# A change to a kernel

A Trainium2 kernel in Tile. Each change is traced through the code before it is run; then its result is given, and at the end why.

## The inputs

From the reference program:

~~~python
D_MODEL = 1024
BATCH = 1
SEQ = 256
DEPTH = 2
GRID_W = 64
CTX_LEN = 256
HEAD_DIM = 64
N_HEADS_A = 8
N_KV_A = 2
N_HEADS_B = 8
N_KV_B = 2
G_A = N_HEADS_A // N_KV_A
G_B = N_HEADS_B // N_KV_B
QA = N_HEADS_A * HEAD_DIM
KVA = N_KV_A * HEAD_DIM
QB = N_HEADS_B * HEAD_DIM
KVB = N_KV_B * HEAD_DIM
IN_PROJ_WIDTH = QA + 2 * KVA + QB + 2 * KVB
IN_SPLITS = (QA, QA + KVA, QA + 2 * KVA, QA + 2 * KVA + QB, QA + 2 * KVA + QB + KVB)
MIX_OUT_WIDTH = QA + QB
WINDOW = 128
Q_BLOCK = 128
ROPE_THETA = 10000.0
ATTN_SCALE = HEAD_DIM ** -0.5
CONV_WIDTH = 3
D_FF = 2816
N_EXPERTS = 8
TOP_K = 2
D_FF_EXPERT = 3584
N_ADA = 6
EPS = 1e-6
N_ATTN_LAYERS = (DEPTH + 1) // 2
N_CONV_LAYERS = DEPTH // 2
kernel_name = 'hybrid_dit_gqa_window_shortconv_moe'
_drawn_inputs = setup_inputs
def setup_inputs(seed: int = 0) -> dict:
    key = jax.random.key(seed)
    ks = jax.random.split(key, 25)
    f32 = jnp.float32
    D = D_MODEL
    NE, NO = N_ATTN_LAYERS, N_CONV_LAYERS
    def nrm(k, shape, scale):
        return jax.random.normal(k, shape, f32) * scale
    return {
        'x': nrm(ks[0], (BATCH, SEQ, D), 1.0),
        'c': nrm(ks[1], (BATCH, D), 1.0),
        'ctx': nrm(ks[2], (BATCH, CTX_LEN, D), 1.0),
        'c_ctx': nrm(ks[3], (D,), 1.0),
        'ada_w': nrm(ks[4], (DEPTH, D, N_ADA * D), 0.5 * D ** -0.5),
        'ada_b': nrm(ks[5], (DEPTH, N_ADA * D), 0.01),
        'norm1_g': 1.0 + nrm(ks[6], (DEPTH, D), 0.05),
        'norm2_g': 1.0 + nrm(ks[7], (DEPTH, D), 0.05),
        'attn_w_in': nrm(ks[8], (NE, D, IN_PROJ_WIDTH), D ** -0.5),
        'attn_w_out': nrm(ks[9], (NE, MIX_OUT_WIDTH, D), MIX_OUT_WIDTH ** -0.5),
        'qnorm_a': 1.0 + nrm(ks[10], (NE, HEAD_DIM), 0.05),
        'knorm_a': 1.0 + nrm(ks[11], (NE, HEAD_DIM), 0.05),
        'qnorm_b': 1.0 + nrm(ks[12], (NE, HEAD_DIM), 0.05),
        'knorm_b': 1.0 + nrm(ks[13], (NE, HEAD_DIM), 0.05),
        'sink_b': nrm(ks[14], (NE, N_HEADS_B), 0.5),
        'ffn_w_gate': nrm(ks[15], (NE, D, D_FF), D ** -0.5),
        'ffn_w_up': nrm(ks[16], (NE, D, D_FF), D ** -0.5),
        'ffn_w_down': nrm(ks[17], (NE, D_FF, D), D_FF ** -0.5),
        'conv_w_in': nrm(ks[18], (NO, D, 3 * D), D ** -0.5),
        'conv_w': nrm(ks[19], (NO, CONV_WIDTH, D), CONV_WIDTH ** -0.5),
        'conv_w_out': nrm(ks[20], (NO, D, D), D ** -0.5),
        'router_w': nrm(ks[21], (NO, D, N_EXPERTS), D ** -0.5),
        'moe_w_gate': nrm(ks[22], (NO, N_EXPERTS, D, D_FF_EXPERT), D ** -0.5),
        'moe_w_up': nrm(ks[23], (NO, N_EXPERTS, D, D_FF_EXPERT), D ** -0.5),
        'moe_w_down': nrm(ks[24], (NO, N_EXPERTS, D_FF_EXPERT, D), D_FF_EXPERT ** -0.5),
    }
def setup_inputs(seed=0):
    import zlib
    import numpy as np
    out = dict(_drawn_inputs(seed))
    spreads = {}
    factors = {'qnorm_a': 8.0, 'knorm_a': 8.0, 'qnorm_b': 8.0, 'knorm_b': 8.0, 'sink_b': 8.0}
    for name, (base, spread) in spreads.items():
        noise = np.random.default_rng([zlib.crc32(name.encode()), seed]).standard_normal(out[name].shape)
        drawn = base * np.exp(spread * noise) if base else spread * noise
        out[name] = jnp.asarray(drawn.astype(out[name].dtype))
    for name, factor in factors.items():
        out[name] = (out[name] * factor).astype(out[name].dtype)
    return out
~~~

## The kernel

This version passes the check below. Parts that the changes do not touch are left out, as marked.

~~~python
from contextlib import ExitStack
import numpy as np
import concourse.bass as bass
import concourse.tile as tile
from concourse import mybir
F32 = mybir.dt.float32
F32R = mybir.dt.float32r
I32 = mybir.dt.int32
AF = mybir.ActivationFunctionType
OP = mybir.AluOpType
AX = mybir.AxisListType
D = 1024
KD = D // 128
S = 256
NT = S // 128
NE = 8
FC = 512
NFC = 3584 // FC
NG = 2816 // 256
EPS = 1e-6
NEG = -1e30
V_C, V_CC, V_N1, V_N2, V_AB, V_CW, V_R = 0, 1, (2, 4), (3, 5), (6, 12), 18, 21
C_TRI, C_M0, C_M1, C_IO, C_COS, C_SIN, C_NSIN, C_LT8, C_END = (0, 128, 256, 384, 512, 576, 640, 704, 768)
def trunk(ctx, tc, i, out, dbg=None):
# ... lines 25 to 27 left out
    def pool(name, bufs, space=None, side="left"):
        kw = {"space": space} if space else {"side": side}
        return tc.tile_pool(name=name, bufs=bufs, reuse_waits="tile", **kw)
    PS = bass.MemoryType.PSUM
    const = ctx.enter_context(pool("const", 1))
    small = ctx.enter_context(pool("small", 2))
    raw1 = ctx.enter_context(pool("raw1", 5))
    cur = {}
    def acc():
        return cur["acc"].tile([128, 512], F32, name="acc")
    def pm():
        return cur["pm"].tile([128, 512], F32, name="pm")
    def dump(name, ap):
        if name in dbg:
            sp.dma_start(dbg[name], ap)
    raws = [(raw1, 5)]
    turn = [0]
    def load(src, n=2048):
        order = [p for p, b in raws for _ in range(b)]
        p = order[turn[0] % len(order)]
        turn[0] += 1
        t = p.tile([128, 2048], F32, name="raw")
        sp.dma_start(t[:, :n], src)
        return t
    def parts(r, p):
        hi = p.tile([128, 1024], F32R, name="hi")
        lo = p.tile([128, 1024], F32R, name="lo")
        act.activation(hi, r, AF.Copy)
        dve.tensor_sub(lo, r, hi.bitcast(F32))
        return hi, lo
# ... lines 58 to 70 left out
    LEAD = 7
    FIRST = 4 + 3 * NG + 16
    extra = {}
    ready, at, used = {}, [0, None], [0]
    def feed(upto):
        while at[0] <= min(upto, 2 * len(order) - 1):
            u, h = divmod(at[0], 2)
            if h == 0:
                if u in extra:
                    at[1] = extra.pop(u)()
                    sp.dma_start(at[1], order[u])
                else:
                    at[1] = load(order[u])
            ready[at[0]] = parts(at[1][:, h * 1024:(h + 1) * 1024], cur["early"] if at[0] < 4 else cur["split"])
            at[0] += 1
    def take(lead=LEAD):
        feed(used[0] + lead)
        used[0] += 1
        return ready.pop(used[0] - 1)
    vec = const.tile([128, 29, 8], F32, name="vec")
    cid = const.tile([128, 130], F32, name="cid")
    cst = const.tile([128, C_END], F32, name="cst")
    x = const.tile([128, NT, D], F32, name="x")
    ident, sel = cid[:, 0:128], cid[:, 128:130]
    iota = cst[:, C_IO:C_IO + 128]
    epsd = const.tile([128, 1], F32, name="epsd")
    eps64 = const.tile([128, 1], F32, name="eps64")
    one = const.tile([128, 1], F32, name="one")
    spad = const.tile([128, KD, 32], F32, name="spad")
    ada = [const.tile([128, 6, KD, 2], F32, name=f"ada{l}") for l in range(2)]
    amod = {(l, n): const.tile([128, KD, 2], F32, name=f"amod{l}{n}") for l in range(2) for n in range(2)}
    def modulate(l, n, ks=slice(0, KD)):
        w = ks.stop - ks.start
        g = vec[:, (V_N1 if n == 0 else V_N2)[l], ks]
        r = 1 if l else 2
        dve.scalar_tensor_tensor(amod[l, n][:, ks, 0:r], ada[l][:, 3 * n + 1, ks, 0:r], 1.0,
                                 g[:, :, None].to_broadcast([128, w, r]), op0=OP.add, op1=OP.mult)
    pending = [(8 + 4 * (w - 2) + j, 0, w, j) for w in range(2, 6) for j in range(4)]
    pending += [(24 + 4 * w + j, 1, w, j) for w in range(6) for j in range(4)]
    def ada_sum(raw, ps):
        raw = raw.rearrange("p (k c) -> p k c", k=KD)
        for h in range(2):
            for q in range(4):
                kk = h * 4 + q
                pe.matmul(ps[q * 32:(q + 1) * 32, 0:256], spad[:, kk, :], raw[:, kk, :],
                          start=(h == 0), stop=(h == 1), tile_position=(0, q * 32))
    def ada_copy(ps):
        sb = small.tile([128, 256], F32, name="adasb")
        act.copy(sb, ps[:, 0:256])
        return sb
    def ada_turn(ps, sb):
        for m in range(2):
            pe.matmul(ps[:, 2 * m:2 * m + 2], sb[:, m * 128:(m + 1) * 128], sel, start=True, stop=True)
    def ada_add(ps, l, ws, k0):
        if len(ws) == 2:
            dst, bias = ada[l][:, ws[0]:ws[1] + 1, k0, :], vec[:, V_AB[l] + ws[0]:V_AB[l] + ws[1] + 1, k0]
        else:
            dst, bias = ada[l][:, ws[0], k0:k0 + 2, :], vec[:, V_AB[l] + ws[0], k0:k0 + 2]
        dve.tensor_add(dst, ps[:, 0:4].rearrange("p (m r) -> p m r", m=2), bias[:, :, None].to_broadcast([128, 2, 2]))
    class Unit:
        def __init__(self, n=0):
            self.idx, self.l, self.w, self.j = pending.pop(n)
            self.raw = load(i["ada_w"][self.idx])
        def sum(self, ps):
            self.ps = ps
            ada_sum(self.raw, ps)
        def copy(self):
            self.sb = ada_copy(self.ps)
        def turn(self):
            ada_turn(self.ps, self.sb)
        def finish(self):
            self.turn()
            self.add()
        def add(self):
            ada_add(self.ps, self.l, (self.w,), 2 * self.j)
            if self.j == 3 and self.w in (1, 4):
                modulate(self.l, (self.w - 1) // 3)
    quick = {}
    def ada_vector():
        idx, l, w, j = pending.pop(0)
        raw = load(i["ada_w"][idx]).rearrange("p (k c) -> p k c", k=KD)
        if j == 0:
            quick["a"] = ph.tile([128, 4, 256], F32, name="adav", bufs=1)
        a = quick["a"][:, j]
        dve.tensor_scalar(a, raw[:, 0], spad[:, 0, 0:1], None, op0=OP.mult)
        for k in range(1, KD):
            dve.scalar_tensor_tensor(a, raw[:, k], spad[:, k, 0:1], a, op0=OP.mult, op1=OP.add)
        quick["n"] = (l, w, j + 1)
    def ada_vector_turn():
        l, w, n = quick["n"]
        ps = pm()
        for m in range(2 * n):
            c = slice((m % 2) * 128, (m % 2) * 128 + 128)
            pe.matmul(ps[:, m:m + 1], quick["a"][:, m // 2, c], one, start=True, stop=True)
        dve.tensor_add(ada[l][:, w, 0:2 * n, 0], ps[:, 0:2 * n], vec[:, V_AB[l] + w, 0:2 * n])
        if w in (1, 4):
            modulate(l, (w - 1) // 3)
    def gate_rows(l, w, hs=(0, 1), g=None):
        g = g or cur["gate"].tile([128, D], F32, name="g")
        for h in hs:
            ps = pm()
            for k in range(4):
                pe.transpose(ps[:, k * 128:(k + 1) * 128],
                             ada[l][:, w, 4 * h + k, 0:1].to_broadcast([128, 128]), ident)
            act.copy(g[:, h * 512:(h + 1) * 512], ps)
        return g
    def root(st, ss):
        if ss.shape[1] == 2:
            dve.tensor_add(ss[:, 0:1], ss[:, 0:1], ss[:, 1:2])
        act.activation(st, ss[:, 0:1], AF.Sqrt, bias=epsd, scale=1.0 / D)
        dve.reciprocal(st, st)
    def halves(w):
        return [[p[:, 512 * h:512 * h + 512] for h in range(2)] for p in w]
    def mac(ps, hh, hl, wh, wl, first, last):
        for j, p in enumerate(ps):
            pe.matmul(p, hh, wh[j], start=first, stop=False)
        for j, p in enumerate(ps):
            pe.matmul(p, hh, wl[j], start=False, stop=False)
        for j, p in enumerate(ps):
            pe.matmul(p, hl, wh[j], start=False, stop=last)
# ... lines 191 to 195 left out
    xT = pX.enter_context(pool("xt", 1)).tile([128, KD, 512], F32, name="xT")
    vv = att.tile([128, 4, 256], F32, name="vv")
    rows = att.tile([128, 264], F32, name="rows")
    T1 = att.tile([128, NT, 4, 2, 32], F32, name="T1")
    T2 = att.tile([128, NT, 4, 2, 32], F32, name="T2")
    rq = att.tile([128, NT, 16], F32, name="rq")
    nsk = att.tile([128, 8], F32, name="nsk")
# ... lines 203 to 206 left out
    pa2 = pA2.enter_context(pool("pa2", 2))
    cur["acc"] = pP.enter_context(pool("accA", 6, PS))
    cur["pm"] = pP.enter_context(pool("pmA", 2, PS))
    hh = pa.tile([128, KD, S], F32R, name="hh")
    hl = pa.tile([128, KD, S], F32R, name="hl")
    qh_ = pa.tile([128, KD, 1024], F32R, name="qh_")
    ql_ = pa.tile([128, KD, 1024], F32R, name="ql_")
    class Row:
        pass
    def fetch(s, t):
        if s:
            r = pa2.tile([128, D], F32, name="xh")
            sp.dma_start(r, i["ctx"][t * 128:(t + 1) * 128, :])
            return r
        sp.dma_start(x[:, t], i["x"][t * 128:(t + 1) * 128, :])
        return x[:, t]
    def normed(src, s):
        dst = src if s else pa2.tile([128, D], F32, name="xh")
        ss = small.tile([128, 2], F32, name="ss")
        for h in range(2):
            c = slice(512 * h, 512 * h + 512)
            act.activation(xT[:, 2 * h:2 * h + 2, 256:512], src[:, c].rearrange("p (a b) -> p a b", a=2), AF.Square,
                           accum_out=ss[:, h:h + 1])
        st = small.tile([128, 1], F32, name="st")
        root(st, ss)
        dve.tensor_scalar(dst, src, st, None, op0=OP.mult)
        return dst
    def turned_rows(xh, s, t, g, ps):
        for k in range(4):
            kk = 4 * g + k
            pe.transpose(ps[:, k * 128:(k + 1) * 128], xh[:, kk * 128:(kk + 1) * 128], ident)
        dst = xT[:, 4 * g:4 * g + 4, s * 256 + t * 128:s * 256 + t * 128 + 128]
        (act.copy if t else dve.tensor_copy)(dst, ps.rearrange("p (k c) -> p k c", k=4))
    def modulated(k, s):
        c = slice(s * 256, (s + 1) * 256)
        full = pa2.tile([128, 256], F32, name="full")
        if s:
            dh, dl = (pa2.tile([128, 256], F32R, name=n, bufs=4) for n in ("ch", "cl"))
        else:
            dh, dl = hh[:, k], hl[:, k]
        a, b = amod[0, 0][:, k, s:s + 1], ada[0][:, 0, k, s:s + 1]
        act.activation(dh, xT[:, k, c], AF.Identity, scale=a, bias=b)
        dve.tensor_scalar(full, xT[:, k, c], a, b, op0=OP.mult, op1=OP.add)
        dve.tensor_sub(dl, full, dh.bitcast(F32))
        return dh, dl
    def w_in_parts(k, raw):
        kvh, kvl = (pa2.tile([128, 512], F32R, name=n, bufs=4) for n in ("kvh", "kvl"))
        act.activation(kvh, raw[:, 1024:1536], AF.Copy)
        act.activation(qh_[:, k], raw[:, 0:1024], AF.Copy)
        dve.tensor_sub(kvl, raw[:, 1024:1536], kvh.bitcast(F32))
        dve.tensor_sub(ql_[:, k], raw[:, 0:1024], qh_[:, k].bitcast(F32))
        return kvh, kvl
# ... lines 259 to 270 left out
    warm = small.tile([128, 1], F32, name="warm", bufs=1)
    act.activation(warm, epsd, AF.Sqrt)
    kvacc = [acc() for _ in range(2)]
    q0 = [acc() for _ in range(2)]
    kvacc += [acc() for _ in range(2)]
    hc, kv = {}, {}
    class Shift:
        def __init__(self, k, ps):
            self.k, self.ps = k, ps
            ada_sum(ada_raw[k], self.ps)
            self.sb = ada_copy(self.ps)
        def finish(self):
            ada_turn(self.ps, self.sb)
            ada_add(self.ps, 0, (0, 1), self.k)
            modulate(0, 0, slice(self.k, self.k + 1))
            modulated(self.k, 0)
    def keys(k, t):
        if t < 2:
            c = slice(t * 128, (t + 1) * 128)
            a, b = hh[:, k, c], hl[:, k, c]
        else:
            c = slice((t - 2) * 128, (t - 1) * 128)
            a, b = (p[:, c] for p in hc[k])
        mac([kvacc[t]], a, b, [kv[k][0]], [kv[k][1]], k == 0, k == KD - 1)
    def queries(ps, k, t, g=slice(0, 2)):
        c = slice(t * 128, (t + 1) * 128)
        w = [h[g] for h in halves((qh_[:, k], ql_[:, k]))]
        mac(ps, hh[:, k, c], hl[:, k, c], *w, k == 0, k == KD - 1)
    xh = [normed(src[0, t], 0) for t in range(NT)]
    step = Shift(0, kvacc[2])
    for g in range(2):
        for t in range(NT):
            turned_rows(xh[t], 0, t, g, pm())
        if g == 0:
            step.finish()
    kv[0] = w_in_parts(0, in_raw[0])
    step = Shift(1, kvacc[3])
    LAG = 2
    for k in range(KD):
# ... lines 310 to 319 left out
        if k == 0:
            src.update({(1, t): fetch(1, t) for t in range(NT)})
            step.finish()
        keys(k, 0)
        if k == KD - 1:
# ... lines 325 to 336 left out
        if k + 2 < KD:
            step.finish()
        if k >= LAG:
            keys(k - LAG, 3)
# ... lines 341 to 356 left out
    def rope(dst, src, t, g, n, tmp):
        t1 = T1[:, t, g].rearrange("p g e c -> p g (e c)")
        dve.tensor_mul(dst, src, t1[:, :, None, :].to_broadcast([128, *n, 64]))
        for e in range(2):
            dve.tensor_mul(tmp[:, :, :, e * 32:(e + 1) * 32], src[:, :, :, (1 - e) * 32:(2 - e) * 32],
                           T2[:, t, g, e][:, :, None, :].to_broadcast([128, *n, 32]))
        dve.tensor_add(dst, dst, tmp)
    pB = ExitStack()
    pb = pB.enter_context(pool("pb", 1))
    sqs = [hk.tile([128, 1024], F32, name="sq")] * 2
    qf = {(0, 1): xT[:, 4], (1, 0): xT[:, 6], (1, 1): xT[:, 7]}
    kTh = pb.tile([128, 4, 512], F32R, name="kTh")
    kTl = pb.tile([128, 4, 512], F32R, name="kTl")
    qT = {0: pb.tile([128, 16, 128], F32R, name="qT0")}
    class Keys:
        def __init__(self, s):
            self.s = s
            self.psum = kvacc[2 * s:2 * s + 2]
            self.sq = hk.tile([128, 2, 4, 64], F32, name="kj", bufs=2)
            for m in range(2):
                act.activation(self.sq[:, m].rearrange("p h c -> p (h c)"), self.psum[m][:, 0:256], AF.Square)
        def sums(self):
            self.ss = hk.tile([128, 8], F32, name="kss", bufs=2)
            dve.reduce_sum(self.ss, self.sq.rearrange("p m h c -> p (m h) c"), axis=AX.X)
            act.activation(self.ss, self.ss, AF.Sqrt, bias=epsd, scale=1.0 / 64)
        def values(self):
            for m in range(2):
                act.copy(vv[:, 2 - 2 * self.s + m], self.psum[m][:, 256:512])
        def heads(self):
            dve.reciprocal(self.ss, self.ss)
            kn = hk.tile([128, 2, 4, 64], F32, name="kn")
            tmp = hk.tile([128, 4, 64], F32, name="kt")
# ... lines 389 to 403 left out
        def turn(self, m, banks):
            kc = 2 - 2 * self.s + m
            for e, dst in enumerate((kTh, kTl)):
                for h in range(4):
                    pe.transpose(banks[e][:, h * 128:(h + 1) * 128],
                                 self.ks[:, e, 4 * m + h].rearrange("p d c -> p (d c)"), ident)
                (dve.tensor_copy if e else act.copy)(dst[:, :, kc * 128:(kc + 1) * 128],
                                                     banks[e].rearrange("p (k c) -> p k c", k=4))
    def query_squares(srcs, t, g0=0):
        for g, src in enumerate(srcs, g0):
            act.activation(sqs[t][:, 512 * g:512 * g + 512], src, AF.Square)
    def query_sums(t, g):
        dve.reduce_sum(rq[:, t, 8 * g:8 * g + 8], sqs[t][:, 512 * g:512 * g + 512].rearrange("p (h c) -> p h c", c=64),
                       axis=AX.X)
    def query_root(t):
        act.activation(rq[:, t], rq[:, t], AF.Sqrt, bias=eps64, scale=1.0)
        dve.reciprocal(rq[:, t], rq[:, t])
    class Heads:
        def __init__(self, src, t, g):
            self.t, self.g = t, g
            self.src = src.rearrange("p (h c) -> p h c", c=64)
            self.qr = pb.tile([128, 8, 64], F32, name="qr")
            self.tmp = pb.tile([128, 8, 64], F32, name="qj")
            self.qs = pb.tile([128, 8, 2, 64], F32R, name="qs")
        def half(self, e):
            dve.tensor_mul(self.tmp[:, :, e * 32:(e + 1) * 32], self.src[:, :, (1 - e) * 32:(2 - e) * 32],
                           T2[:, self.t, self.g, e][:, None, :].to_broadcast([128, 8, 32]))
        def begin(self):
            t1 = T1[:, self.t, self.g].rearrange("p e c -> p (e c)")
            dve.tensor_mul(self.qr, self.src, t1[:, None, :].to_broadcast([128, 8, 64]))
            self.half(0)
        def add(self):
            self.half(1)
            dve.tensor_add(self.qr, self.qr, self.tmp)
        def high(self):
            act.copy(self.qs[:, :, 0], self.qr)
        def low(self):
            dve.tensor_sub(self.qs[:, :, 1], self.qr, self.qs[:, :, 0].bitcast(F32))
        def turn(self, a, ps):
            for j in range(4):
                pe.transpose(ps[:, j * 128:(j + 1) * 128],
                             self.qs[:, 4 * a + j].rearrange("p e c -> p (e c)").bitcast(F32), ident)
        def store(self, a, ps, copy):
            copy(qT[self.t][:, 8 * self.g + 4 * a:8 * self.g + 4 * a + 4], ps.rearrange("p (k c) -> p k c", k=4))
# ... lines 448 to 493 left out
    oTh, oTl = (ot.tile([128, KD, S], F32R, name=n) for n in ("oTh", "oTl"))
    cur["early"] = pD.enter_context(pool("early", 4, side="right"))
    pb2 = pC.enter_context(pool("pb2", 4, side="right"))
    qT[1] = pB.enter_context(pool("pb3", 1)).tile([128, 16, 128], F32R, name="qT1")
    cur["acc"] = ctx.enter_context(pool("acc", 4, PS))
    ptp = pP.enter_context(pool("pt", 2, PS))
    oop = pP.enter_context(pool("oo", 1, PS))
    cur["pm"] = pP.enter_context(pool("ad", 1, PS))
    mask = pb2.tile([128, NT, 128], F32R, name="mask", bufs=1)
    idr = pb2.tile([128, 128], F32R, name="idr", bufs=1)
    class Pair:
        oacc = {}
        def __init__(self, t, j):
            self.t, self.j, self.kv = t, j, j // 2
        def scores(self):
            self.banks = [acc() for _ in range(2)]
            t = self.t
            for e, ps in enumerate(self.banks):
                q = qT[t][:, 2 * self.j + e]
                pe.matmul(ps, q, kTh[:, self.kv, :], start=True, stop=False)
                if self.j >= 4:
                    mk = slice(384, 512) if t == 0 else slice(256, 384)
                    pe.matmul(ps[:, mk], idr, mask[:, t], start=False, stop=False)
                pe.matmul(ps, q, kTl[:, self.kv, :], start=False, stop=True)
        def most(self):
            t, j = self.t, self.j
            self.mx = pb2.tile([128, 2], F32, name="mx")
            for e, ps in enumerate(self.banks):
                dve.reduce_max(self.mx[:, e:e + 1], ps, axis=AX.X)
            dve.scalar_tensor_tensor(self.mx, self.mx, -1.0, rq[:, t, 2 * j:2 * j + 2], op0=OP.mult, op1=OP.mult)
            if j >= 4:
                sk = nsk[:, 2 * j - 8:2 * j - 6]
                dve.tensor_tensor(self.mx, self.mx, sk, op=OP.min)
                self.ex = pb2.tile([128, 2], F32, name="ex")
                dve.tensor_sub(self.ex, self.mx, sk)
        def weights(self):
            t, j = self.t, self.j
            self.den = pb2.tile([128, 2], F32, name="den")
            self.p = []
            if j >= 4:
                act.activation(self.ex, self.ex, AF.Exp)
            for e in range(2):
                p = pb2.tile([128, 512], F32, name="p", bufs=6)
                act.activation(p, self.banks[e], AF.Exp, bias=self.mx[:, e:e + 1],
                               scale=rq[:, t, 2 * j + e:2 * j + e + 1], accum_out=self.den[:, e:e + 1])
                self.p.append(p)
        def normalise(self):
            if self.j >= 4:
                dve.tensor_add(self.den, self.den, self.ex)
            dve.reciprocal(self.den, self.den)
            for e in range(2):
                dve.tensor_scalar(self.p[e], self.p[e], self.den[:, e:e + 1], None, op0=OP.mult)
        def turn(self):
            self.tp = [ptp.tile([128, 512], F32, name="pt") for _ in range(2)]
            for e in range(2):
                for kc in range(4):
                    pe.transpose(self.tp[e][:, kc * 128:(kc + 1) * 128], self.p[e][:, kc * 128:(kc + 1) * 128], ident)
        def turned(self):
            self.pts = [pb2.tile([128, 512], F32, name="pt") for _ in range(2)]
            for e in range(2):
                act.copy(self.pts[e], self.tp[e])
        def values(self):
            t, j = self.t, self.j
            if j % 4 == 0:
                Pair.oacc[t, j // 4] = oop.tile([128, 512], F32, name="oo")
            ob = Pair.oacc[t, j // 4]
            c = slice((j % 4) * 128, (j % 4) * 128 + 128)
            for kc in range(4):
                for e in range(2):
                    pe.matmul(ob[64 * e:64 * e + 64, c], vv[:, kc, self.kv * 64:self.kv * 64 + 64],
                              self.pts[e][:, kc * 128:(kc + 1) * 128], start=(kc == 0), stop=(kc == 3),
                              tile_position=(0, 64 * e))
        def finish(self):
            if self.j % 4 == 3:
                t, j = self.t, self.j
                ks, c = slice(j - 3, j + 1), slice(t * 128, (t + 1) * 128)
                v = Pair.oacc[t, j // 4].rearrange("p (k c) -> p k c", k=4)
                act.copy(oTh[:, ks, c], v)
                dve.tensor_sub(oTl[:, ks, c], v, oTh[:, ks, c].bitcast(F32))
    def out_step(t, ws, ks):
        c = slice(t * 128, (t + 1) * 128)
        for k in ks:
            mac(mix[t], oTh[:, k, c], oTl[:, k, c], *halves(ws[k]), k == 0, k == KD - 1)
    pairs = [Pair(t, j) for t in range(NT) for j in range(8)]
    NP = len(pairs)
    later = {0: (0, 1), 4: (1, 0), 8: (1, 1)}
    stored, units = [], []
    done = []
    for n in range(NP + 3):
        unit = Unit() if n < NP else None
        units.append(unit)
        new = n // 4 * 4 if n // 4 * 4 in later else None
        for f in stored:
            f()
        stored = []
        if n >= 4:
            pairs[n - 4].finish()
        for u in done:
            u.add()
# ... lines 593 to 606 left out
        if unit:
            unit.sum(pm() if n > 1 else ptp.tile([128, 512], F32, name="pt"))
# ... lines 609 to 624 left out
        if new is not None and n >= new + 2:
            a = n - new - 2
            ps = ptp.tile([128, 512], F32, name="pt")
            more.turn(a, ps)
            stored.append(lambda a=a, ps=ps, h=more: h.store(a, ps, act.copy))
        if unit and n:
            done = units[n - 1:] if n == 1 else [unit]
            for u in done:
                u.turn()
        if NP - 4 <= n < NP:
            feed(n - NP + 4)
        if n == NP:
# ... lines 637 to 640 left out
            feed(7)
            mix = [[acc() for _ in range(2)] for _ in range(NT)]
            w_out = [take(0) for _ in range(KD)]
            out_step(0, w_out, range(4))
            g1 = gate_rows(0, 2, (0,))
        if n == NP + 1:
            feed(9)
            out_step(0, w_out, range(4, KD))
            gate_rows(0, 2, (1,), g1)
    pairs[-1].finish()
    pC.close()
    pP.close()
# ... lines 653 to 656 left out
    def add_rows(accs, g, t, h, ss):
        c = slice(512 * h, 512 * h + 512)
        tmp = mt.tile([128, 512], F32, name="rtmp")
        dve.tensor_mul(tmp, accs[t][h], g[:, c])
        dve.tensor_add(x[:, t, c], x[:, t, c], tmp)
        act.activation(tmp, x[:, t, c], AF.Square, accum_out=ss[:, h:h + 1])
    def first_rows(accs, g):
        ss = small.tile([128, 2], F32, name="ss")
        for h in range(2):
            add_rows(accs, g, 0, h, ss)
        return ss
    class Boundary:
        def __init__(self, accs, g, l, n, skip=0):
            self.accs, self.g, self.l, self.n = accs, g, l, n
            self.xs = mp.tile([128, NT, D], F32, name="xhat")
            self.units = [Unit(skip) for _ in range(4)]
        def scale(self, t, st):
            dve.tensor_scalar(self.xs[:, t, 0:512], x[:, t, 0:512], st, None, op0=OP.mult)
            act.activation(self.xs[:, t, 512:1024], x[:, t, 512:1024], AF.Copy, scale=st)
        def flip(self, t, g):
            for k in range(2):
                kk = 2 * g + k
                pe.transpose(self.turn[g][:, k, t * 128:(t + 1) * 128], self.xs[:, t, kk * 128:(kk + 1) * 128], ident)
        def hidden(self, kk, th, tl):
            ps = self.turn[kk // 2][:, kk % 2]
            a, b = amod[self.l, self.n][:, kk, 0:1], ada[self.l][:, 3 * self.n, kk, 0:1]
            full = mt.tile([128, S], F32, name="full")
            act.activation(th[:, kk], ps, AF.Identity, scale=a, bias=b)
            if kk % 2:
                act.activation(full, ps, AF.Identity, scale=a, bias=b)
            else:
                dve.tensor_scalar(full, ps, a, b, op0=OP.mult, op1=OP.add)
            dve.tensor_sub(tl[:, kk], full, th[:, kk].bitcast(F32))
        def middle(self, ss0):
            u = self.units
            ss1 = small.tile([128, 2], F32, name="ss")
            st0, st1 = (small.tile([128, 1], F32, name="st") for _ in range(2))
            root(st0, ss0)
            self.scale(0, st0)
            add_rows(self.accs, self.g, 1, 0, ss1)
            u[0].sum(acc())
            u[0].copy()
            add_rows(self.accs, self.g, 1, 1, ss1)
            u[1].sum(acc())
            u[1].copy()
            self.turn = [pm().rearrange("p (k c) -> p k c", k=2) for _ in range(4)]
            for g in range(4):
                self.flip(0, g)
            u[0].turn()
            u[2].sum(acc())
            u[1].turn()
            root(st1, ss1)
            self.scale(1, st1)
            u[0].add()
            u[1].add()
            u[2].copy()
        def next(self):
            th = ph.tile([128, KD, S], F32R, name="th", bufs=1)
            tl = ph.tile([128, KD, S], F32R, name="tl", bufs=1)
            for g in range(4):
                self.flip(1, g)
                self.hidden(2 * g, th, tl)
                self.hidden(2 * g + 1, th, tl)
                if g == 0:
                    self.units[2].turn()
                    self.units[2].add()
            ws = [take(LEAD - n) for n in range(4)]
            ps = [acc()[:, 0:S] for _ in range(4)]
            for k in range(KD):
                c = slice(k * 128, (k + 1) * 128)
                for p, (hi, lo) in zip(ps, ws):
                    pe.matmul(p, hi[:, c], th[:, k], start=(k == 0), stop=False)
                    pe.matmul(p, lo[:, c], th[:, k], start=False, stop=False)
                    pe.matmul(p, hi[:, c], tl[:, k], start=False, stop=(k == KD - 1))
            self.units[3].sum(pm())
            self.units[3].copy()
            return th, tl, ps[0:2], ps[2:4]
    def dense(ps, th, tl):
        for s in range(2):
            hi, lo = take()
            d = ps[:, s * S:(s + 1) * S]
            for k in range(KD):
                c = slice(k * 128, (k + 1) * 128)
                pe.matmul(d, hi[:, c], th[:, k], start=(k == 0), stop=False)
                pe.matmul(d, hi[:, c], tl[:, k], start=False, stop=False)
                pe.matmul(d, lo[:, c], th[:, k], start=False, stop=(k == KD - 1))
    def two(v):
        hi = ph.tile([128, 512], F32R, name="yh")
        lo = ph.tile([128, 512], F32R, name="yl")
        act.copy(hi, v)
        dve.tensor_sub(lo, v, hi.bitcast(F32))
        return hi, lo
    def project(accs, y, first):
        for s in range(2):
            w = halves(take())
            for t in range(NT):
                c = slice(s * S + t * 128, s * S + (t + 1) * 128)
                mac(accs[t], y[0][:, c], y[1][:, c], *w, first and s == 0, False)
    def project_rows(accs, ws, y, t):
        for s in range(2):
            c = slice(s * S + t * 128, s * S + (t + 1) * 128)
            mac(accs[t], y[0][:, c], y[1][:, c], *halves(ws[s]), False, s == 1)
    step = Boundary(mix, g1, 0, 1)
    ss = first_rows(mix, g1)
    feed(11)
    out_step(1, w_out, range(KD))
    step.middle(ss)
    pD.close()
    actx.close()
    ph = mctx.enter_context(pool("ph", 2))
    th, tl, *first = step.next()
    dump("x1", x)
    raw2 = ctx.enter_context(pool("raw2", 3, side="right"))
    raws.append((raw2, 3))
    ffn = [[acc() for _ in range(2)] for _ in range(NT)]
    prev = None
    def columns(v):
        return [(slice(n * S, (n + 1) * S), p) for n, p in enumerate(v)] if type(v) is list else [(slice(0, 2 * S), v)]
    for g in range(NG):
        if g:
            first = pm(), pm()
            for p in first:
                dense(p, th, tl)
        if g == 1:
            step.units[3].finish()
        if g in (4, 8):
            ada_vector_turn()
        if g == 1:
            gate = gate_rows(0, 5)
        sg = ph.tile([128, 512], F32, name="sg")
        hd = ph.tile([128, 512], F32, name="hd")
        for (c, pg), (_, pu) in zip(*map(columns, first)):
            act.activation(sg[:, c], pg, AF.Silu)
            dve.tensor_mul(hd[:, c], pu, sg[:, c])
        y = two(hd)
        if prev:
            project(ffn, prev, g == 1)
        prev = y
        ada_vector()
    act.activation(warm, epsd, AF.Sqrt)
    ws = [take(5), take(4)]
    step = Boundary(ffn, gate, 1, 0, 1)
    project_rows(ffn, ws, prev, 0)
    ss = first_rows(ffn, gate)
    project_rows(ffn, ws, prev, 1)
    step.middle(ss)
    th, tl, *first = step.next()
    dump("x2", x)
    extra[FIRST + 5] = lambda: mp.tile([128, NT, D], F32, name="xhat").rearrange("p t d -> p (t d)")
    m1 = ctx.enter_context(pool("m1", 1, side="right"))
    am, bm, rw = amod[1, 1], ada[1][:, 3], vec[:, V_R:V_R + 8, :]
    rp = m1.tile([128, KD, NE], F32, name="rp")
    br = m1.tile([128, NE], F32, name="br")
    lg = m1.tile([128, NT, NE], F32, name="lg")
    over = m1.tile([128, 1], I32, name="over")
    tri = m1.tile([128, 128], F32R, name="tri")
    ones = m1.tile([128, 128], F32R, name="ones")
    dve.tensor_copy(tri, cst[:, C_TRI:C_TRI + 128])
    dve.tensor_scalar(ones, cst[:, C_TRI:C_TRI + 128], 0.0, 1.0, op0=OP.mult, op1=OP.add)
    zp = [ph.tile([128, 2, S + 2], F32, name=f"zp{n}", bufs=1) for n in range(2)]
    for z in zp:
        dve.memset(z[:, :, 0:1], 0.0)
        dve.memset(z[:, :, S + 1:S + 2], 0.0)
    mix = [[acc() for _ in range(2)] for _ in range(NT)]
    prev = None
    for j in range(4):
        b = list(first) if j == 0 else [pm(), pm()]
        if j:
            for p in b:
                dense(p, th, tl)
        pcc, pu = b
        cs = ph.tile([128, 2, S], F32, name="sg")
        z = zp[j % 2]
        for m, ((_, p), (_, u)) in enumerate(zip(columns(pcc), columns(pu))):
            n = m + 1 if j == 0 else 2
            d = cs[:, m:n]
            act.copy(d, p.rearrange("p (k c) -> p k c", c=S))
            dve.tensor_mul(z[:, m:n, 1:S + 1], u.rearrange("p (k c) -> p k c", c=S), d)
        cv = ph.tile([128, 2, S], F32, name="hd")
        for m in range(2):
            k = 2 * j + m
            dve.tensor_scalar(cv[:, m], z[:, m, 0:S], vec[:, V_CW, k:k + 1], None, op0=OP.mult)
            for w in (1, 2):
                dve.scalar_tensor_tensor(cv[:, m], z[:, m, w:w + S], vec[:, V_CW + w, k:k + 1], cv[:, m],
                                         op0=OP.mult, op1=OP.add)
        pb_ = pm()
        dense(pb_, th, tl)
        if j in (1, 3):
            ada_vector_turn()
        if j == 1:
            gate = gate_rows(1, 2)
        dve.tensor_mul(cv, pb_.rearrange("p (k c) -> p k c", k=2), cv)
        y = two(cv.rearrange("p k c -> p (k c)"))
        if prev:
            project(mix, prev, j == 1)
        prev = y
        if j == 0:
            step.units[3].finish()
            ada_vector()
        if j in (1, 2):
            ada_vector()
        if j == 2:
            dve.tensor_mul(rp, rw, am[:, :, 0:1].to_broadcast([128, KD, NE]))
            ps = pm()
            for k in range(KD):
                pe.matmul(ps[:, 0:NE], bm[:, k, 0:1].to_broadcast([128, 128]), rw[:, k], start=(k == 0),
                          stop=(k == KD - 1))
            dve.tensor_copy(br, ps[:, 0:NE])
            units = [Unit() for _ in range(2)]
    ws = [take(6), take(5)]
    rs = const.tile([128, NT], F32, name="rs")
    flat = [pm().rearrange("p (k c) -> p k c", k=2) for _ in range(4)]
    hT = ph.tile([128, KD, S], F32, name="th", bufs=1)
    sl = m1.tile([128, NT, NE], F32R, name="sl")
    pos = m1.tile([128, NT, NE], F32, name="pos")
    lt8 = cst[:, C_LT8:C_LT8 + 64].rearrange("p (a b) -> p a b", a=8)
    def flip_rows(t, g, copy):
        c = slice(t * 128, (t + 1) * 128)
        for k in range(2):
            kk = 2 * g + k
            pe.transpose(flat[g][:, k, c], x[:, t, kk * 128:(kk + 1) * 128], ident)
        copy(hT[:, 2 * g:2 * g + 2, c], flat[g][:, :, c])
    def logits(t, ks):
        for k in ks:
            pe.matmul(pl[:, t * 8:t * 8 + 8], hT[:, k, t * 128:(t + 1) * 128], rp[:, k], start=(k == 0),
                      stop=(k == KD - 1))
    def choose(t):
        dve.scalar_tensor_tensor(lg[:, t], pl[:, t * 8:t * 8 + 8], rs[:, t:t + 1], br, op0=OP.mult, op1=OP.add)
        gt = m1.tile([128, 8, 8], F32, name="gt")
        eq = m1.tile([128, 8, 8], F32, name="eq")
        rank = m1.tile([128, NE], F32, name="rank")
        lj = lg[:, t, None, :].to_broadcast([128, 8, 8])
        li = lg[:, t, :, None].to_broadcast([128, 8, 8])
        dve.tensor_tensor(eq, lj, li, op=OP.is_equal)
        dve.tensor_tensor(gt, lj, li, op=OP.is_gt)
        dve.tensor_mul(eq, eq, lt8)
        dve.tensor_add(gt, gt, eq)
        dve.reduce_sum(rank, gt, axis=AX.X)
        dve.tensor_scalar(sl[:, t], rank, 1.5, None, op0=OP.is_lt)
    project_rows(mix, ws, prev, 0)
    ss = first_rows(mix, gate)
    project_rows(mix, ws, prev, 1)
    pl = acc()
    root(rs[:, 0:1], ss)
    for g in range(4):
        flip_rows(0, g, act.copy)
    ss = small.tile([128, 2], F32, name="ss")
    add_rows(mix, gate, 1, 0, ss)
    logits(0, range(KD))
    add_rows(mix, gate, 1, 1, ss)
    for g in range(2):
        flip_rows(1, g, act.copy)
    units[0].sum(acc())
    choose(0)
    for g in range(2, 4):
        flip_rows(1, g, dve.tensor_copy if g % 2 else act.copy)
    logits(1, range(KD))
    root(rs[:, 1:2], ss)
    units[1].sum(acc())
    choose(1)
    for u in units:
        u.copy()
    slf = sl.rearrange("p t e -> p (t e)")
    pp = acc()
    pe.matmul(pp[:, 0:16], tri, slf, start=True, stop=False)
    pe.matmul(pp[:, 8:16], ones, sl[:, 0], start=False, stop=True)
    dve.scalar_tensor_tensor(pos.rearrange("p t e -> p (t e)"), pp[:, 0:16], 1.0, slf.bitcast(F32), op0=OP.add,
                             op1=OP.mult)
    mctx.close()
    me = ctx.enter_context(pool("me", 2))
    late = ExitStack()
    lp = late.enter_context(pool("late", 1))
    for n in range(2):
        extra[FIRST + 10 + n] = lambda n=n: lp.tile([128, 2048], F32, name=f"late{n}")
    gts = m1.tile([128, NT, NE], F32, name="gts")
    def gates():
        mx = m1.tile([128, NT], F32, name="mx")
        sm = m1.tile([128, NT], F32, name="sm")
        n = pm()
        pe.matmul(n[:, 0:8], ones, sl[:, 0], start=True, stop=False)
        pe.matmul(n[:, 0:8], ones, sl[:, 1], start=False, stop=True)
        dve.reduce_max(mx, lg, axis=AX.X)
        dve.tensor_sub(gts, lg, mx[:, :, None].to_broadcast([128, NT, NE]))
        act.activation(gts, gts, AF.Exp)
        dve.tensor_mul(gts, gts, sl.bitcast(F32))
        dve.reduce_sum(sm, gts, axis=AX.X)
        dve.reciprocal(sm, sm)
        dve.tensor_mul(gts, gts, sm[:, :, None].to_broadcast([128, NT, NE]))
        most = m1.tile([128, 1], F32, name="most")
        dve.reduce_max(most, n[:, 0:8], axis=AX.X)
        dve.tensor_scalar(over, most, 128.5, None, op0=OP.is_gt)
        for u in units:
            u.finish()
        dump("lg", lg)
        dump("gts", gts)
        dump("pos", pos)
    class Expert:
        pass
    def choice(E, e, scaled):
        name, n = ("os", 1) if scaled else ("oh", 2)
        c = me.tile([128, NT, 128], F32, name=name, bufs=n)
        for t in range(NT):
            if scaled:
                dve.tensor_scalar(c[:, t], iota, pos[:, t, e:e + 1], rs[:, t:t + 1], op0=OP.is_equal, op1=OP.mult)
            else:
                dve.tensor_scalar(c[:, t], iota, pos[:, t, e:e + 1], None, op0=OP.is_equal)
        setattr(E, name, c)
    def gather(E, e, ks):
        if ks[0] == 0:
            E.eh = me.tile([128, KD, 128], F32R, name="eh")
            E.el = me.tile([128, KD, 128], F32R, name="el")
        E.ps = pm()
        for k, kk in enumerate(ks):
            for t in range(NT):
                pe.matmul(E.ps[:, k * 128:(k + 1) * 128], x[:, t, kk * 128:(kk + 1) * 128], E.os[:, t],
                          start=(t == 0), stop=(t == NT - 1))
    def gathered(E, e, ks, quick=False):
        h = me.tile([128, 512], F32, name="y", bufs=1)[:, 0:128 * len(ks)].rearrange("p (k c) -> p k c", c=128)
        for k, kk in enumerate(ks):
            ps, a, b = E.ps[:, k * 128:(k + 1) * 128], am[:, kk, 0:1], bm[:, kk, 0:1]
            act.activation(E.eh[:, kk] if quick else h[:, k], ps, AF.Identity, scale=a, bias=b)
            if quick:
                dve.tensor_scalar(h[:, k], ps, a, b, op0=OP.mult, op1=OP.add)
        ks = slice(ks[0], ks[-1] + 1)
        if not quick:
            act.copy(E.eh[:, ks], h)
        dve.tensor_sub(E.el[:, ks], h, E.eh[:, ks].bitcast(F32))
        if ks.stop == KD:
            choice(E, e, False)
    def slots(E, e):
        E.ps = pm()
        for t in range(NT):
            pe.transpose(E.ps[:, t * 128:(t + 1) * 128], E.oh[:, t], ident)
        for t in range(NT):
            pe.matmul(E.ps[:, S:S + 1], E.oh[:, t], gts[:, t, e:e + 1], start=(t == 0), stop=(t == NT - 1))
    def slotted(E):
        E.ohT = me.tile([128, S], F32R, name="ohT", bufs=3)
        E.gs = me.tile([128, 1], F32, name="gs")
        act.copy(E.ohT, E.ps[:, 0:S])
        act.copy(E.gs, E.ps[:, S:S + 1])
    def flip(C):
        C.ps = pm()
        for k in range(4):
            pe.transpose(C.ps[:, k * 128:(k + 1) * 128], C.hd[:, k * 128:(k + 1) * 128], ident)
    def turned(C):
        C.dh = me.tile([128, 512], F32R, name="dh", bufs=1)
        C.dl = me.tile([128, 512], F32R, name="dl", bufs=1)
        act.copy(C.dh, C.ps)
        dve.tensor_sub(C.dl, C.ps, C.dh.bitcast(F32))
    def hidden_part(C):
        sg = me.tile([128, 512], F32, name="sg", bufs=1)
        act.activation(sg, C.g, AF.Silu)
        C.hd = me.tile([128, 512], F32, name="hd", bufs=1)
        dve.tensor_mul(C.hd, C.u, sg)
    def output(E, q):
        if "y" not in cur:
            late.close()
            cur["y"] = ctx.enter_context(pool("ys", 4))
        y = me.tile([128, 512], F32, name="y", bufs=1)
        yh = cur["y"].tile([128, 512], F32R, name="yh")
        yl = cur["y"].tile([128, 512], F32R, name="yl")
        dve.scalar_tensor_tensor(y, E.accs[q], E.gs, g2[:, 512 * q:512 * q + 512], op0=OP.mult, op1=OP.mult)
        act.copy(yh, y)
        dve.tensor_sub(yl, y, yh.bitcast(F32))
        E.ys[q] = (yh, yl)
    def scatter(pair, q, t):
        ps = pair[-1].ps = pm()
        for n, E in enumerate(pair):
            for m, y in enumerate(E.ys[q]):
                pe.matmul(ps, E.ohT[:, t * 128:(t + 1) * 128], y, start=(n + m == 0),
                          stop=(n + 1 == len(pair) and m == 1))
    def scattered(pair, q, t):
        c = slice(512 * q, 512 * q + 512)
        if "macc" not in cur:
            cur["macc"] = mp.tile([128, NT, D], F32, name="xhat")
        macc = cur["macc"]
        dve.tensor_add(macc[:, t, c], (x if pair[0] is experts[0] else macc)[:, t, c], pair[-1].ps)
    hooks = {}
    def hook(n, p, f, *a):
        hooks.setdefault((n, p), []).append((f, a))
    def run(n, p):
        for f, a in hooks.pop((n, p), []):
            f(*a)
    experts = [Expert() for _ in range(NE)]
    for e, E in enumerate(experts):
        E.ys = [None, None]
        n = e * NFC
        if e:
            hook(n - 4, 10, choice, E, e, True)
            for g in range(2):
                ks = range(4 * g, 4 * g + 4)
                hook(n - 3 + g, 2, gather, E, e, ks)
                hook(n - 3 + g, 4, gathered, E, e, ks)
            hook(n - 1, 2, slots, E, e)
            hook(n - 1, 3, slotted, E)
        if e + 1 < NE:
            for q in range(2):
                hook(n + NFC + 1 + q, 0, output, E, q)
            if e % 2:
                pair = experts[e - 1:e + 1]
                for m in range(4):
                    hook(n + NFC + 2 + m, 6, scatter, pair, m // 2, m % 2)
                    hook(n + NFC + 2 + m, 8, scattered, pair, m // 2, m % 2)
    choice(experts[0], 0, True)
    for g in range(4):
        ks = range(2 * g, 2 * g + 2)
        gather(experts[0], 0, ks)
        gathered(experts[0], 0, ks, True)
    g2 = cur["gate"].tile([128, D], F32, name="g")
    hook(1, 1, gates)
    hook(3, 2, gate_rows, 1, 5, (0, 1), g2)
    hook(2, 2, slots, experts[0], 0)
    hook(2, 3, slotted, experts[0])
    last, final = None, len(chunks) - 1
    for n in range(len(chunks)):
        e, c = chunks[n]
        E = experts[e]
        if c == 0:
            E.accs = [acc(), acc()]
        C = Expert()
        C.g, C.u = pm(), pm()
        for p in range(8):
            run(n, p)
            if last and p == 3:
                flip(last)
            if last and p == 4:
                turned(last)
            half, m, j = p // 4, (p // 2) % 2, p % 2
            hi, lo = take(LEAD if n < final else 3)
            for k in range(2):
                f = slice(k * 512, (k + 1) * 512)
                kk = 4 * half + 2 * j + k
                mac([C.u if m else C.g], E.eh[:, kk], E.el[:, kk], [hi[:, f]], [lo[:, f]],
                    kk == 0, kk == KD - 1)
        for p in range(8, 12):
            run(n, p)
            if p == (8 if n == 0 else 9):
                hidden_part(C)
            if last:
                s = p - 8
                w = take(LEAD if n < final else 2)
                k = slice(s * 128, (s + 1) * 128)
                r = last.c * 4 + s
                mac(last.E.accs, last.dh[:, k], last.dl[:, k], *halves(w), r == 0, r == 4 * NFC - 1)
        C.E, C.c = E, c
        last = C
    flip(last)
    turned(last)
    ends = {(q, t): pm() for q in range(2) for t in range(NT)}
    def end(E, q, t, first):
        for m, y in enumerate(E.ys[q]):
            pe.matmul(ends[q, t], E.ohT[:, t * 128:(t + 1) * 128], y, start=first and m == 0, stop=not first and m == 1)
    macc = cur["macc"]
    for q, t in ends:
        end(experts[-2], q, t, True)
    w = [halves(take(3)) for _ in range(4)]
    for q in range(2):
        for s in range(4):
            k = slice(s * 128, (s + 1) * 128)
            mac(E.accs[q:q + 1], last.dh[:, k], last.dl[:, k], w[s][0][q:q + 1], w[s][1][q:q + 1], False, s == 3)
    output(E, 0)
    for t in range(NT):
        end(E, 0, t, False)
    y = me.tile([128, 512], F32, name="sg", bufs=1)
    dve.scalar_tensor_tensor(y, E.accs[1], E.gs, g2[:, 512:1024], op0=OP.mult, op1=OP.mult)
    for t in range(NT):
        pe.matmul(ends[1, t], E.ohT[:, t * 128:(t + 1) * 128].bitcast(F32), y, start=False, stop=True)
    for q, t in ends:
        c = slice(512 * q, 512 * q + 512)
        dve.tensor_add(macc[:, t, c], macc[:, t, c], ends[q, t])
        sp.dma_start(out[t * 128:(t + 1) * 128, c], macc[:, t, c])
    manual.close()
    flag = nc.values_load(over[0:1, 0:1], min_val=0, max_val=1)
    with tc.If(flag > 0):
        spill(tc, i, out, load, pm, acc, me, m1, x, macc, rs, am, bm, pos, gts, g2, iota, ident)
def spill(tc, i, out, load, pm, acc, me, m1, x, macc, rs, am, bm, pos, gts, g2, iota, ident):
    nc = tc.nc
    pe, act, dve, sp = nc.tensor, nc.scalar, nc.vector, nc.sync
    p2 = m1.tile([128, NT, NE], F32, name="p2")
    dve.tensor_scalar(p2, pos, 128.0, None, op0=OP.subtract)
    for e in range(NE):
        oh = me.tile([128, NT, 128], F32, name="oh")
        os = me.tile([128, NT, 128], F32, name="os", bufs=1)
        for t in range(NT):
            dve.tensor_scalar(oh[:, t], iota, p2[:, t, e:e + 1], None, op0=OP.is_equal)
            dve.tensor_scalar(os[:, t], oh[:, t], rs[:, t:t + 1], None, op0=OP.mult)
        h = me.tile([128, KD, 128], F32, name="eh")
        for g in range(2):
            ps = pm()
            for k in range(4):
                kk = 4 * g + k
                for t in range(NT):
                    pe.matmul(ps[:, k * 128:(k + 1) * 128], x[:, t, kk * 128:(kk + 1) * 128], os[:, t],
                              start=(t == 0), stop=(t == NT - 1))
            for k in range(4):
                kk = 4 * g + k
                dve.tensor_scalar(h[:, kk], ps[:, k * 128:(k + 1) * 128], am[:, kk, 0:1], bm[:, kk, 0:1],
                                  op0=OP.mult, op1=OP.add)
        accs = [acc(), acc()]
        for c in range(NFC):
            pg, pu = pm(), pm()
# ... lines 1158 to 1163 left out
            sg = me.tile([128, 512], F32, name="sg", bufs=1)
            act.activation(sg, pg, AF.Silu)
            hd = me.tile([128, 512], F32, name="hd", bufs=1)
# ... lines 1167 to 1170 left out
            dT = me.tile([128, 512], F32, name="y", bufs=1)
# ... lines 1172 to 1180 left out
        ohT = me.tile([128, 512], F32, name="sg", bufs=1)
# ... lines 1182 to 1185 left out
        for q in range(2):
            c = slice(512 * q, 512 * q + 512)
            y = me.tile([128, 512], F32, name="y", bufs=1)
# ... lines 1189 to 1218 left out
def layout(x, c, ctx, c_ctx, ada_w, ada_b, norm1_g, norm2_g, attn_w_in, attn_w_out, qnorm_a, knorm_a, qnorm_b,
           knorm_b, sink_b, ffn_w_gate, ffn_w_up, ffn_w_down, conv_w_in, conv_w, conv_w_out, router_w, moe_w_gate,
           moe_w_up, moe_w_down):
    A = np.ascontiguousarray
    def col(v):
        return np.asarray(v).reshape(-1, KD, 128).transpose(2, 0, 1)
# ... lines 1225 to 1235 left out
    aw = np.asarray(ada_w).reshape(2, KD, 128, 6, D)
    units = [np.concatenate([aw[0, :, :, w, k * 128:(k + 1) * 128] for w in range(2)], axis=2) for k in range(KD)]
    for l in range(2):
        for w in range(2 if l == 0 else 0, 6):
            units += [aw[l, :, :, w, j * 256:(j + 1) * 256] for j in range(4)]
    a["ada_w"] = A(np.stack(units).transpose(0, 2, 1, 3)).reshape(48, 128, 2048)
    heads = lambda o, n: (o + 64 * np.arange(n)[:, None] + de[None, :]).reshape(-1)
    order = np.concatenate([heads(0, 8), heads(768, 8), heads(512, 2), heads(1280, 2),
# ... lines 1244 to 1257 left out
def kernel(**inputs):
    import concourse.bacc as bacc
    from concourse.bass_utils import run_bass_kernel_spmd
    arrays = {f"in_{n}_dram": a for n, a in layout(**inputs).items()}
    nc = bacc.Bacc("TRN2", target_bir_lowering=False, num_devices=1)
    ins = {n[3:-5]: nc.dram_tensor(n, a.shape, mybir.dt.from_np(a.dtype), kind="ExternalInput").ap()
           for n, a in arrays.items()}
    out = nc.dram_tensor("out_0_dram", (S, D), F32, kind="ExternalOutput").ap()
    with tile.TileContext(nc) as tc, ExitStack() as ctx:
        trunk(ctx, tc, ins, out)
    r = run_bass_kernel_spmd(nc, [arrays], core_ids=[0])
    return r.results[0]["out_0_dram"].reshape(1, S, D)
~~~

## The check

Each version is built for the chip and then run in the instruction-level simulator with its race detector on. The run must end, and the outputs must be finite and agree with the reference within bounds. A version can fail by a data race, a semaphore race, a deadlock, NaN or inf, wrong values, a read of memory that it has not written, or a refusal by the build. The simulator fills memory that was never written with NaN and refuses most reads of bytes that still belong to an earlier tile. Tile gives a tile its slot at its first write; tiles of one tag take their slots in the order in which the code first writes them, while other ready work may be reordered; a deadlock over slots is found when the kernel is built.

## Change 1, to the kernel above

~~~diff
--- before.py
+++ after.py
@@ -865,7 +865,6 @@
             units = [Unit() for _ in range(2)]
     ws = [take(6), take(5)]
     rs = const.tile([128, NT], F32, name="rs")
-    flat = [pm().rearrange("p (k c) -> p k c", k=2) for _ in range(4)]
     hT = ph.tile([128, KD, S], F32, name="th", bufs=1)
     sl = m1.tile([128, NT, NE], F32R, name="sl")
     pos = m1.tile([128, NT, NE], F32, name="pos")
@@ -893,11 +892,18 @@
         dve.tensor_add(gt, gt, eq)
         dve.reduce_sum(rank, gt, axis=AX.X)
         dve.tensor_scalar(sl[:, t], rank, 1.5, None, op0=OP.is_lt)
+    for u in units[0:1]:
+        u.sum(pm())
     project_rows(mix, ws, prev, 0)
+    for u in units[0:1]:
+        u.copy()
     ss = first_rows(mix, gate)
     project_rows(mix, ws, prev, 1)
+    for u in units[0:1]:
+        u.finish()
     pl = acc()
     root(rs[:, 0:1], ss)
+    flat = [pm().rearrange("p (k c) -> p k c", k=2) for _ in range(4)]
     for g in range(4):
         flip_rows(0, g, act.copy)
     ss = small.tile([128, 2], F32, name="ss")
@@ -906,7 +912,6 @@
     add_rows(mix, gate, 1, 1, ss)
     for g in range(2):
         flip_rows(1, g, act.copy)
-    units[0].sum(acc())
     choose(0)
     for g in range(2, 4):
         flip_rows(1, g, dve.tensor_copy if g % 2 else act.copy)
@@ -914,8 +919,7 @@
     root(rs[:, 1:2], ss)
     units[1].sum(acc())
     choose(1)
-    for u in units:
-        u.copy()
+    units[1].copy()
     slf = sl.rearrange("p t e -> p (t e)")
     pp = acc()
     pe.matmul(pp[:, 0:16], tri, slf, start=True, stop=False)
@@ -945,8 +949,7 @@
         most = m1.tile([128, 1], F32, name="most")
         dve.reduce_max(most, n[:, 0:8], axis=AX.X)
         dve.tensor_scalar(over, most, 128.5, None, op0=OP.is_gt)
-        for u in units:
-            u.finish()
+        units[1].finish()
         dump("lg", lg)
         dump("gts", gts)
         dump("pos", pos)
~~~

### Trace

1. The hunks, in order.
 - Hunk 1 removes the early `flat` list of four `pm()` tiles.
 - Hunk 2 adds `units[0].sum(pm())` before `project_rows(mix, ws, prev, 0)`, its `copy()` after, and its `finish()` after the t=1 projection. It then creates `flat` after `pl = acc()` and `root`.
 - Hunk 3 removes `units[0].sum(acc())`.
 - Hunk 4 copies only `units[1]`.
 - Hunk 5 finishes only `units[1]` in `gates`.
 - Touched: PSUM tags `acc` and `pm`, SBUF tags `raw` and `adasb`, and `ada[1]`.

2. Which units are these? `pending` starts with 40 entries. The attention loop pops 16 (layer 0), the first boundary 4 (layer 1, w=0), and the FFN loop 11 (w=1, w=2, w=3 j=0..2). `Boundary(ffn, gate, 1, 0, 1)` skips one entry and pops w=4 j=0..3. The convolution loop pops w=3 j=3, then w=5 j=0 and j=1. So `units` holds w=5 j=2 and j=3. `units[0].finish()` writes `ada[1][:, 5, 4:6, :]`; its `modulate` branch needs j=3 with w in (1, 4), so it does not run.

3. Does any reader want that slice before it is written, or now see it too early? The reader of w=5 is `gate_rows(1, 5)`, hooked at (3, 2), later than both finishes. The vector turn at j=3 has n=2 and writes k 0..1 of column 0. Neither it nor the w=3 view `bm` overlaps the new write. Closed.

4. Names. `flip_rows` closes over `flat`, but its first call follows the moved assignment. `pl` still precedes `logits`. `units` is bound at j=2, before the new loops. Nothing is unbound.

5. PSUM tag `pm`. Its depth is in left-out lines; with four `acc` banks in an eight-bank memory it can be at most four, and `flat` needs four live at once. At j=3 the order is `pcc`, `pu`, `pb_`, the vector turn's `ps`. The new u0 tile takes `pcc`'s slot s; `act.copy(d, p...)` released that slot. Then flat[0..2] take s+1, s+3, s+2 (released by the z multiply, the vector turn's add and the `cv` multiply), and flat[3] takes s again.

6. Can flat[3] wait for ever on u0? Its last accessor is `ada_add` on VectorE, emitted inside `finish()` before any flip. That add needs two PE turns, which need the ScalarE `adasb` copy, which needs the PE sum. All are emitted earlier and none needs a flip. The closing line is `u.finish()`, placed above the `flat` assignment.

7. PSUM tag `acc`. Let `mix` occupy slots 0..3. Formerly pl, u0, u1, pp took 0, 1, 2, 3. Now pl takes 0, u1 takes 1, pp takes 2, and expert 0's two accumulators take 3 and 0. Slot 3 was mix[1][1], last read by `add_rows(mix, gate, 1, 1, ss)`; slot 0 was `pl`, last read by `choose(1)`. Both precede the experts. Expert 1's accumulators, created at chunk 7, get 2 and 1 when first written at chunk 8. u1 lets go in `gates` at (1, 1), and pp after the `pos` operation. No cycle arises.

8. The new PE neighbours: does u0's sum stall PE on a raw tile that never arrives? `Unit()` issued its load at j=2, and the slot there waits on earlier `raw` tiles whose `parts` or matmuls are already emitted. Moving the sum forward frees that tile sooner. `adasb` has two buffers; u0's copy is released by its turn before u1's copy, so that tag loosens too.

9. Accumulation bits. `ada_sum` gives each 32-row quadrant its own start at h=0 and stop at h=1 over columns 0:256. The Trainium skill's PSUM page says `first_mm` clears bits over a bank in the written quadrants only, so the four quadrants' groups do not disturb one another. The two turns each start and stop in one matmul on columns 0:2 and 2:4; the second clear erases bits, not the finished data. `mix` lies in other banks, so its open accumulation is untouched.

10. Bank access by three engines: PE sum, ScalarE copy, PE turn, VectorE add, then PE flip in slot s. They are RAW, WAR or reuse dependencies on one tile or slot, which Tile turns into waits. Every column read in `copy` (0:256) and `add` (0:4) was written over all 128 partitions. Operand kinds and shapes equal those of u1's path, with PSUM read by ScalarE and VectorE only.

11. Weighing. No fault was found. The riskiest new access is flat[3] reusing u0's bank, closed by `u.finish()` standing ahead of the flips. The hidden `pm` depth leaves slight doubt. The forecast is that the version finishes with matching values.

Verdict before the run: it passes the check (chance of passing: 94 in 100).

### Result

The version passed the check.

## Why change 1 passed

A near version deadlocked:

~~~text
DeadlockException: Deadlock detected!
Tile raw_5630 (needed by I-5631, InstDMACopy from kernel.py::50) is waiting for a slot of tag 'raw' (without tag= or offset=, a tile's tag is its name) of pool 'raw1' (bufs=5); all of that tag's slots are held by raw_5052, raw_5499, raw_5515, raw_5559, raw_5581.
Tile pm_5341 (needed by I-5351, InstMatmult from kernel.py::876) is waiting for a slot of tag 'pm' (without tag= or offset=, a tile's tag is its name) of pool 'pm' (bufs=4); all of that tag's slots are held by pm_5290, pm_5338, pm_5339, pm_5340.
If the tiles on a line above must be live at the same time, raise bufs= for their tag or give some of them another tag.
[cut]
~~~

From that version to this one:

~~~diff
--- before.py
+++ after.py
@@ -893,9 +893,13 @@
         dve.reduce_sum(rank, gt, axis=AX.X)
         dve.tensor_scalar(sl[:, t], rank, 1.5, None, op0=OP.is_lt)
-    units[0].sum(pm())
+    for u in units[0:1]:
+        u.sum(pm())
     project_rows(mix, ws, prev, 0)
+    for u in units[0:1]:
+        u.copy()
     ss = first_rows(mix, gate)
-    units[0].copy()
     project_rows(mix, ws, prev, 1)
+    for u in units[0:1]:
+        u.finish()
     pl = acc()
     root(rs[:, 0:1], ss)
@@ -946,6 +950,5 @@
         dve.reduce_max(most, n[:, 0:8], axis=AX.X)
         dve.tensor_scalar(over, most, 128.5, None, op0=OP.is_gt)
-        for u in units:
-            u.finish()
+        units[1].finish()
         dump("lg", lg)
         dump("gts", gts)
~~~

The easiest place to break was tag `pm`. The message prints `bufs=4`, and `flat` needs four live tiles at once, because each one is written by `flip_rows(0, g, act.copy)` and again by `flip_rows(1, ...)`. Unit 0's sum now also takes a `pm()` tile, before `flat`.

The line that keeps this right is `u.finish()` in the loop above `flat = [pm()...]`. It emits both `ada_turn` matmuls and the `ada_add` that is the tile's last reader, so the slot can be freed without any flip having run.

The near version left the finish in `gates`, as `for u in units:` / `u.finish()`, hooked at (1, 1). That is after all the flips. Its message fits: `pm_5341` waits while `pm_5290` and `pm_5338` to `pm_5340` hold all four slots. Likely `pm_5290` is unit 0's tile, the next three are `flat[0]` to `flat[2]`, and `pm_5341` is `flat[3]`. The `raw` line is likely a consequence of the stalled queue. The earlier `copy` also differs, but a copy alone does not free the tile, since `ada_turn` writes it again.

The deciding rule, that a tile waits for a free slot of its tag, comes from the message. The simulator pass settles nothing about the chip.

The trace in hindsight. Step 6 decided it: it asked whether `flat[3]` could wait for ever on unit 0's tile and closed that with `u.finish()` ahead of the flips, which is the line the near version lacked.

Step 3 is false in one count: "has n=2 and writes k 0..1". `ada_vector_turn` writes `ada[l][:, w, 0:2 * n, 0]`, so n=2 gives 0:4, that is k 0..3. Unit 0 writes 4:6, so there is still no overlap.

Step 5 rested on a left-out pool line for the depth of `pm` and bounded it at four; the message confirms `bufs=4`, which settles the doubt named in step 11.

To carry over. When, in a kernel whose engines issue in written order under `tc.manual_schedule`, a unit's sum is moved onto a PSUM tag whose slots are all needed at once shortly after, check that the tile's last access, not merely its copy, is emitted before the first write of the tile that needs its slot.
